# A change to a kernel

A Trainium2 kernel in raw Bass. Each change is traced through the code before it is run; then its result is given, and at the end why.

## The inputs

From the reference program:

~~~python
D_MODEL = 1024
BATCH = 1
SEQ = 1024
DEPTH = 1
CHUNK = 64
N_MIXERS = 2
D_FF = 2816
N_Q_HEADS = 16
N_KV_HEADS = 4
HEAD_DIM = 64
GQA_GROUP = N_Q_HEADS // N_KV_HEADS
Q_DIM = N_Q_HEADS * HEAD_DIM
KV_DIM = N_KV_HEADS * HEAD_DIM
QKV_DIM = Q_DIM + 2 * KV_DIM
WINDOW = 128
WINDOW_CHUNKS = WINDOW // CHUNK
N_PREV_CHUNKS = WINDOW_CHUNKS - 1
KEY_SPAN = WINDOW_CHUNKS * CHUNK
EXPAND = 2
D_INNER = EXPAND * D_MODEL
SSM_HEAD_DIM = 64
SSM_HEADS = D_INNER // SSM_HEAD_DIM
SSM_GROUPS = 8
HEADS_PER_GROUP = SSM_HEADS // SSM_GROUPS
D_STATE = 128
CONV_WIDTH = 4
CONV_DIM = D_INNER + 2 * SSM_GROUPS * D_STATE
IN_PROJ_DIM = D_INNER + CONV_DIM + SSM_HEADS
DT_MIN = 0.001
DT_MAX = 0.1
NORM_EPS = 1e-6
kernel_name = "hybrid_swa_sink_mamba2_macaron"
_drawn_inputs = setup_inputs
def setup_inputs(seed: int = 0) -> dict:
    key = jax.random.key(seed)
    ks = iter(jax.random.split(key, 40))
    n_attn = (DEPTH + N_MIXERS - 1) // N_MIXERS
    n_ssm = (DEPTH + N_MIXERS - 2) // N_MIXERS
    f32 = jnp.float32
    def nrm(shape, fan_in):
        return jax.random.normal(next(ks), shape, f32) * fan_in ** -0.5
    def gain(shape):
        return 1.0 + 0.02 * jax.random.normal(next(ks), shape, f32)
    def small(shape, s=0.01):
        return s * jax.random.normal(next(ks), shape, f32)
    x = jax.random.normal(next(ks), (BATCH, SEQ, D_MODEL), f32)
    u = jax.random.uniform(next(ks), (n_ssm, SSM_HEADS), f32)
    dt0 = jnp.exp(u * (math.log(DT_MAX) - math.log(DT_MIN)) + math.log(DT_MIN))
    dt_bias = dt0 + jnp.log(-jnp.expm1(-dt0))
    a_log = jnp.log(jax.random.uniform(next(ks), (n_ssm, SSM_HEADS), f32, 1.0, 16.0))
    return {
        "x": x,
        "ffn1_norm": gain((DEPTH, D_MODEL)),
        "ffn1_w_gate": nrm((DEPTH, D_MODEL, D_FF), D_MODEL),
        "ffn1_w_up": nrm((DEPTH, D_MODEL, D_FF), D_MODEL),
        "ffn1_w_down": nrm((DEPTH, D_FF, D_MODEL), D_FF),
        "mix_norm": gain((DEPTH, D_MODEL)),
        "ffn2_norm": gain((DEPTH, D_MODEL)),
        "ffn2_w_gate": nrm((DEPTH, D_MODEL, D_FF), D_MODEL),
        "ffn2_w_up": nrm((DEPTH, D_MODEL, D_FF), D_MODEL),
        "ffn2_w_down": nrm((DEPTH, D_FF, D_MODEL), D_FF),
        "attn_w_qkv": nrm((n_attn, D_MODEL, QKV_DIM), D_MODEL),
        "attn_b_qkv": small((n_attn, QKV_DIM)),
        "attn_sinks": small((n_attn, N_Q_HEADS), 0.5),
        "attn_w_o": nrm((n_attn, Q_DIM, D_MODEL), Q_DIM),
        "attn_b_o": small((n_attn, D_MODEL)),
        "ssm_w_in": nrm((n_ssm, D_MODEL, IN_PROJ_DIM), D_MODEL),
        "ssm_conv_w": nrm((n_ssm, CONV_WIDTH, CONV_DIM), CONV_WIDTH),
        "ssm_conv_b": small((n_ssm, CONV_DIM)),
        "ssm_dt_bias": dt_bias,
        "ssm_a_log": a_log,
        "ssm_d": gain((n_ssm, SSM_HEADS)),
        "ssm_norm": gain((n_ssm, D_INNER)),
        "ssm_w_out": nrm((n_ssm, D_INNER, D_MODEL), D_INNER),
        "final_norm": gain((D_MODEL,)),
    }
def setup_inputs(seed=0):
    import zlib
    import numpy as np
    out = dict(_drawn_inputs(seed))
    spreads = {}
    factors = {'ffn1_norm': 6.908,
     'mix_norm': 8.0,
     'ffn2_norm': 21.663,
     'attn_b_qkv': 5.3,
     'attn_sinks': 8.0,
     'attn_b_o': 46.32,
     'final_norm': 8.441}
    for name, (base, spread) in spreads.items():
        noise = np.random.default_rng([zlib.crc32(name.encode()), seed]).standard_normal(out[name].shape)
        drawn = base * np.exp(spread * noise) if base else spread * noise
        out[name] = __import__('jax').numpy.asarray(drawn.astype(out[name].dtype))
    for name, factor in factors.items():
        out[name] = (out[name] * factor).astype(out[name].dtype)
    return out
~~~

## The kernel

This version passes the check below. Parts that the changes do not touch are left out, as marked.

~~~python
from contextlib import ExitStack
import concourse.bass as bass
from concourse import mybir
P = 128
T, D, F = 1024, 1024, 2816
TT, KD = T // P, D // P
HALF = 512
GROUP = 2 * P
GROUPS = F // GROUP
HEADS, KV_HEADS, DH, CHUNK = 16, 4, 64, 64
KV_DIM = KV_HEADS * DH
EPS = 1e-6
RING = 4
# ... lines 14 to 17 left out
A11, A12, S2, S3, S1, A22, S4, A21 = range(8)
PRODUCTS = 7
# ... lines 20 to 37 left out
N_FFN1, N_MIX, N_FFN2, N_FINAL = 0, TT, 2 * TT, 3 * TT
N_FFN = [N_FFN1, N_FFN2]
QKV_TILES = [("v", 0, 0), ("v", 1, 0)] + [t for i in range(2)
                                          for t in [("k", i, 0)] + [("q", i, e) for e in range(4)]]
# ... lines 42 to 49 stand in the diff
    return (0, 5) if group < 4 else (4, 5)
def qkv_done(n):
    half, j = divmod(n, 12)
# ... lines 53 to 73 stand in the diff
def trunk(nc, x, ffn1_norm, ffn1_w_gate, ffn1_w_up, ffn1_w_down, mix_norm, ffn2_norm,
          ffn2_w_gate, ffn2_w_up, ffn2_w_down, w_qkv, b_qkv, sinks, w_o, b_o, final_norm, out):
    ctx = ExitStack()
    base = -(-nc.sbuf_base // 64) * 64
    def at(name, kb, shape, dt=F32, skip=0):
        return nc.alloc_sbuf_tensor_at(name, shape, dt, offset=base + kb * KB + skip)
    x_res = at("x_res", 0, [P, TT, D])
    hT = at("hT", 32, [P, 2, 2, KD, HALF], F32R)
    w = at("w", 96, [P, 6, 2, KD * P], F32R)
# ... lines 83 to 89 left out
    hn = at("hn", 192, [P, 4, D])
# ... lines 91 to 93 left out
    norm_w = at("norm_w", 208, [P, D])
    q_T = {key: at(f"q_T{key[0]}{key[1]}", 96 + 8 * slot, [P, HALF // CHUNK, 4, CHUNK])
           for key, slot in Q_SLOT.items()}
    forms = at("forms", 32, [P, PRODUCTS, 2, 4, HALF], F32R)
    stage = [at("stage_g", 144, [P, KD, GROUP]), at("stage_u", 152, [P, KD, GROUP])]
    early = [[168, 172], [176, 180], [160, 164]]
    low, high = [[0, 4], [8, 12]], [[16, 20], [24, 28]]
    slot_kb = [early + low + high, early + high + low]
    slot = [[[at(f"slot{q}{k}{m}", slot_kb[q][k][m], [P, 2, 4, P], F32R) for m in range(2)]
# ... lines 103 to 109 stand in the diff
    buf = [at(f"buf{b}", 192 + 2 * b, [P, HALF]) for b in range(7)]
    down_w = [at(f"down_w{r}", kb, [P, GROUPS, HALF]) for r, kb in enumerate((32, 96, 118, 152))]
    B11, B21, B12, B22 = range(4)
    a_ring = [at(f"a_ring{r}", 64 + 4 * r if r < 4 else 158 + 4 * r, [P, 2, HALF], F32R) for r in range(SPLITS)]
    a_raw = [at(f"a_raw{r}", (64 + 4 * r if r < 4 else 158 + 4 * r) + 2, [P, HALF]) for r in range(SPLITS)]
    b_ring = [at(f"b_ring{r}", 80 + 4 * r if r < 4 else 166 + 4 * r, [P, 2, HALF], F32R) for r in range(SPLITS)]
    junk_mix = at("junk_mix", 140, [P, D])
    ident = at("ident", 212, [P, P])
    v_bias = at("v_bias", 212, [P, KV_DIM], skip=512)
# ... lines 119 to 131 left out
    with ctx:
        def sem(name):
            return ctx.enter_context(nc.semaphore(name))
        def bank(name):
            return ctx.enter_context(nc.psum_tensor(name, [P, HALF], F32))
        banks = [bank(f"bank{n}") for n in range(8)]
        x_loaded = [sem(f"x_loaded{t}") for t in range(TT)]
        spilled = [sem(f"spilled{t}") for t in range(TT)]
# ... lines 140 to 171 left out
        square_done = sem("square_done")
        var_done = sem("var_done")
# ... lines 174 to 181 stand in the diff
        turned = sem("turned")
        hT_hi_done = sem("hT_hi_done")
# ... lines 184 to 199 left out
        pv_done = sem("pv_done")
# ... lines 201 to 206 left out
        def nth(i, per, start):
            return i * per + start
# ... lines 209 to 214 stand in the diff
                engine.wait_ge(down_full, 28 * q + 4 * p + 4)
            else:
# ... lines 217 to 219 left out
        def _(sp):
            def row_of(vector):
                return vector.rearrange("(o n) -> o n", o=1).broadcast_to([P, D])
            def load_norm(vector, norms_before):
                if norms_before:
                    sp.wait_ge(hn_done, norms_before)
# ... lines 226 to 231 left out
            def load_x(source, t):
                sp.dma_start(x_res[:, t, :], source[t * P:(t + 1) * P, :]).then_inc(x_loaded[t], 16)
            def spill_x(t):
                sp.wait_ge(ring_free, RING + (R_O + O_UNITS if t < 4 else R_O + 2 * O_UNITS - 2 * (TT - 1 - t)))
                sp.dma_start(x_mid[t * P:(t + 1) * P, :], x_res[:, t, :]).then_inc(spilled[t], 16)
            def load_down_w(q, r, c):
                two, dh = [(0, 0), (1, 0), (0, 1), (1, 1)][r]
                g = slice(4 * c, min(4 * c + 4, GROUPS))
                rows = downs[q].rearrange("(g two p) n -> two p g n", two=2, p=P)
# ... lines 241 to 292 left out
            def feed_forward(q, source):
# ... lines 294 to 297 left out
                before = steps_before(q, GROUPS - 1)
# ... lines 299 to 385 left out
            for n in range(TT - 1):
                t = tile_of(N_FINAL + n)
                sp.wait_ge(hn_done, N_FINAL + n + 1)
                sp.dma_start(out[t * P:(t + 1) * P, :], hn[:, n % 4, :]).then_inc(stored[n % 4], 16)
            t = tile_of(N_FINAL + TT - 1)
            for dh in range(2):
                sp.wait_ge(last_finished, dh + 1)
                cols = slice(dh * HALF, (dh + 1) * HALF)
                sp.dma_start(out[t * P:(t + 1) * P, cols], hn[:, (TT - 1) % 4, cols]).then_inc(stored[(TT - 1) % 4], 16)
            for s in range(4):
                sp.wait_ge(stored[s], 16 * (TT // 4 + (1 if s == (TT - 1) % 4 else 0)))
        @block.gpsimd
        def _(pool):
            pool.memset(ident[:, :], 0.0).then_inc(ident_ready, 1)
# ... lines 400 to 429 stand in the diff
                pool.wait_ge(hn_done, N_MIX + t + 1)
                pool.tensor_tensor(x_res[:, t, :], x_res[:, t, :], b_o_row[:, :], ALU.add).then_inc(b_o_added, 1)
            pool.memset(v_at[0:64, 0, :], 0.0).then_inc(v_zeroed, 1)
            for b in range(32):
# ... lines 434 to 436 left out
                    pool.wait_ge(probs_zeroed, b + 1 if b < 8 else b - 5)
# ... lines 438 to 445 stand in the diff
                mm = None
                for n, ((w_hi, w_lo), (m_hi, m_lo)) in enumerate(parts):
                    for v, (lhs, rhs) in enumerate(((w_hi, m_hi), (w_hi, m_lo), (w_lo, m_hi))):
                        mm = pe.matmul(psum, lhs, rhs, start=(first and n == 0 and v == 0),
                                       stop=(last and n == len(parts) - 1 and v == 2),
                                       skip_group_check=True)
                return mm
            def columns(slot_, half, ks):
# ... lines 454 to 492 stand in the diff
                    pe.wait_ge(hidden_done, 4 * GROUPS * q + (1 if p == 4 else 2))
                three_passes(banks[m if p in (0, 1, 4, 5) else 2 + m][:, :],
                             [((slot[q][b][m][:, 0, kt, :], slot[q][b][m][:, 1, kt, :]),
                               (forms[:, FORM_AT[form], 0, kt, :], forms[:, FORM_AT[form], 1, kt, :]))
                              for kt in range(4)], p % 2 == 0, p % 2 == 1).then_inc(gate_up_done, 1)
            def gate_up_step(q, i, g0, k, m, first=False):
                others = others_before(q, g0)
# ... lines 500 to 506 stand in the diff
                    pe.wait_ge(hidden_done, 4 * GROUPS * q + (3 if k == 0 else 4))
                elif k == 0:
                    pe.wait_ge(hidden_done if m else silu_done, nth(i, 4, 4 * (GROUPS * q + g0)))
                elif k == 1:
                    pe.wait_ge(block_summed, nth(i, 6, 6 * others - 1 + m))
                elif k in (2, 4, 6):
                    pe.wait_ge(part_copied, nth(i, 6, 6 * others + k - 1 + m))
                elif k in (3, 5):
                    pe.wait_ge(block_summed, nth(i, 6, 6 * others + k - 2 + m))
                three_passes(banks[y_bank if k in (1, 3, 5) else x_bank][:, :],
                             [((slot[q][k][m][:, 0, kt, :], slot[q][k][m][:, 1, kt, :]),
                               (forms[:, k, 0, kt, :], forms[:, k, 1, kt, :])) for kt in range(4)],
                             k in (0, 1, 3), k in (1, 5, 6)).then_inc(gate_up_done, 1)
            def group(q, i, g0):
# ... lines 521 to 553 stand in the diff
            def down_tile(q, n, j):
                p, g = divmod(n, GROUPS)
                r = n % SPLITS
                rows = slice(j * P, (j + 1) * P)
                if g == 0 and p >= 2:
                    pe.wait_ge(down_free, 28 * q + 4 * (p - 2) + j + 1)
                mm = three_passes(banks[4 * (1 - p % 2) + j][:, :],
                                  [((a_ring[r][:, 0, rows], a_ring[r][:, 1, rows]),
                                    (b_ring[r][:, 0, :], b_ring[r][:, 1, :]))],
                                  g == 0 and p in (0, 1, 3), g == GROUPS - 1 and p in (1, 5, 6))
                if g == GROUPS - 1:
                    mm.then_inc(down_full, 1)
                elif j == 3 and (n < LAST_STEPS or not q):
                    mm.then_inc(down_step, 1)
# ... lines 568 to 589 left out
            def turn(t):
                if t == 0:
                    pe.wait_ge(down_free, 24)
                elif t >= 2:
                    pe.wait_ge(hT_ready, t - 1)
                pe.wait_ge(hn_done, N_MIX + t + 1)
                for k in range(KD):
                    mm = pe.transpose(banks[2 * (t % 2) + k // 4][:, (k % 4) * P:(k % 4 + 1) * P],
# ... lines 598 to 604 stand in the diff
                if j == 0:
# ... lines 606 to 609 left out
                three_passes(banks[4 + r % RING][:, 0:KV_DIM],
# ... lines 611 to 613 left out
            def qk_unit(half, j, part=None):
# ... lines 615 to 619 left out
                mm = three_passes(banks[4 + r % RING][:, :], columns(QKV_SLOT[j % 3], half, ks),
                                  part != 1, part != 0)
                if part != 0:
                    mm.then_inc(ring_full, 1)
            def o_unit(half, n):
                g, rest = divmod(n, 8)
                j, dh = divmod(rest, 2)
                rows = slice(j * P, (j + 1) * P)
# ... lines 628 to 637 left out
            def scores(u):
# ... lines 639 to 642 left out
                for s in range(2):
                    rows = slice(64 * s, 64 * s + 64)
                    for cc in range(2):
                        c = 2 * (4 * half + j) + cc
                        for pair in range(2):
                            lhs = q_T[half, i][rows, 2 * j + cc, 2 * pair:2 * pair + 2, :].rearrange("p e q -> p (e q)")
                            col = (2 * cc + pair) * P
                            if c == 0:
                                for n in range(2):
                                    mm = pe.matmul(banks[s][:, col + 64 * n:col + 64 * n + 64], lhs,
                                                   k_T[rows, i, 0:64], start=True, stop=True)
                            else:
                                mm = pe.matmul(banks[s][:, col:col + P], lhs,
                                               k_T[rows, i, 64 * (c - 1):64 * (c + 1)], start=True, stop=True)
                    mm.then_inc(scores_done, 1)
            def turn_probs(u):
                for s in range(2):
# ... lines 660 to 665 left out
                    for block_ in range(4):
                        mm = pe.transpose(banks[2 + s][:, block_ * P:(block_ + 1) * P], probs[:, b % 4, block_, :], ident[:, :])
                    mm.then_inc(probs_turned, 1)
            def times_v(u):
                pe.wait_ge(v_split_done, u + 1)
                for s in range(2):
                    pe.wait_ge(probs_T_ready, 2 * u + s + 1)
                    for cc in range(2):
                        cols = slice(cc * 256, (cc + 1) * 256)
                        mm = three_passes(banks[2 + s][:, cols],
                                          [((v_split[:, 0, cc, :], v_split[:, 1, cc, :]),
                                            (probs_T_hi[:, s, cols], probs_T_lo[:, s, cols]))], True, True)
                    mm.then_inc(pv_done, 1)
# ... lines 679 to 685 left out
            pe.wait_ge(hT_ready, TT)
# ... lines 687 to 714 left out
            times_v(15)
# ... lines 716 to 723 stand in the diff
            def hi_of(stage_, slot_view):
                act.activation(slot_view, stage_, ACT.Copy).then_inc(proj_hi, 1)
            def square_to(m, dst):
# ... lines 727 to 730 left out
                act.activation(dst, x_res[:, tile_of(m), :], ACT.Square,
                               accum_out=stat[:, SS, m % 4:m % 4 + 1]).then_inc(square_done, 1)
            def root(m, tiles=1):
                act.wait_ge(var_done, m + tiles)
# ... lines 735 to 742 stand in the diff
                    act.wait_ge(ring_full, R_O + 2 * O_UNITS)
# ... lines 744 to 751 stand in the diff
                    if q and b < 2:
                        act.wait_ge(v_split_done, 16)
                    elif q and b == 2:
                        act.wait_ge(proj_ready, S_O + 16)
                    elif b == 3:
                        act.wait_ge(hn_done, N_FFN[q] + 6)
                        if q:
                            act.wait_ge(spilled[4], 16)
                            act.wait_ge(spilled[5], 16)
                    src = stage[m][:, 4 * (b % 2):4 * (b % 2) + 4, P * (b // 2):P * (b // 2) + P]
                    act.activation(slot[q][b][m][:, 0, :, :], src, ACT.Copy).then_inc(slot_hi, 1)
            def plain_silu(q, c):
                act.wait_ge(gate_up_done, steps_before(q, 1) - 16 + 4 * c + 3)
                act.wait_ge(hn_done, N_FFN[q] + (7 if c < 2 else 8))
                if q:
                    act.wait_ge(spilled[6 if c < 2 else 7], 16)
                act.activation(hidden_first[q][c][:, :], banks[2 * (c % 2)][:, :], ACT.Silu).then_inc(silu_done, 1)
            def slot_hi_of(q, i, g0, k, first=False):
                for m in range(2):
                    if k in (0, 1, 6):
                        act.wait_ge(gate_up_loaded, nth(i, 32, 32 * (GROUPS * q + g0 + 1)))
# ... lines 773 to 779 stand in the diff
                    else:
                        act.wait_ge(slot_sum, nth(i, 8, 8 * others_before(q, g0)
                                                  + (FIRST_SUM if first else SUM_BEFORE)[k] + m + 1))
                        src = raw[q][k][m][:, :, :]
                    act.activation(slot[q][k][m][:, 0, :, :], src, ACT.Copy).then_inc(slot_hi, 1)
            def copy_part(q, i, g0, c):
# ... lines 786 to 791 left out
                act.activation(buf[c][:, :], banks[m][:, :], ACT.Copy).then_inc(part_copied, 1)
# ... lines 793 to 796 left out
            def silu_last(q, i, g0):
# ... lines 798 to 800 left out
                act.activation(buf[6][:, :], banks[0][:, :], ACT.Silu).then_inc(silu_done, 1)
            def down_hi_of(q, n):
# ... lines 803 to 806 left out
                act.activation(a_ring[r][:, 0, :], a_raw[r][:, :], ACT.Copy).then_inc(down_hi, 1)
                src = [B11, B21, B11, B12, B12, B21, B22][p]
                if p in (0, 1, 6):
                    act.wait_ge(down_w_loaded[src][g // 4], 16 * (q + 1))
# ... lines 811 to 815 left out
                act.activation(b_ring[r][:, 0, :], down_w[src][:, g, :], ACT.Copy).then_inc(down_hi, 1)
# ... lines 817 to 849 left out
            def first_groups(q):
                m = N_FFN[q] + 4
                def square(j):
                    if q:
                        act.wait_ge(ring_free, RING + R_O + 2 * O_UNITS - 2 * (3 - j))
                        if j == 0:
                            act.wait_ge(pv_done, 32)
                    else:
                        act.wait_ge(x_loaded[tile_of(m + j)], 16)
                    square_to(m + j, hn[:, j, :])
                def his(first, last):
                    for v in range(first, last):
# ... lines 862 to 898 stand in the diff
                with act.Fori(0, GROUPS - 3) as i:
                    group(q, i, 2)
                group(q, 0, GROUPS - 1, last=True)
            act.wait_ge(started, 1)
            act.activation(stat[:, R0, 0:1], stat[:, RSTD, 0:1], ACT.Sqrt)
# ... lines 904 to 912 stand in the diff
                loads[n % 2] += 32 if QKV_TILES[n % 12][0] == "q" else 16
# ... lines 914 to 967 left out
            def exps(u):
                half, i, j = u // 8, u % 8 // 4, u % 4
                for s in range(2):
# ... lines 971 to 976 left out
                    first = [n for n in range(4) if u % 4 == 0 and u < 8 and n < 2]
# ... lines 978 to 1004 left out
            def take_outputs(u):
                half, i, j = u // 8, u % 8 // 4, u % 4
                for s in range(2):
                    b = 2 * u + s
                    rows = slice(64 * s, 64 * s + 64)
# ... lines 1010 to 1056 left out
                square_to(N_FFN2 + t, junk[:, :])
            root(N_FFN2, 4)
# ... lines 1059 to 1070 stand in the diff
            def square_final(n):
                act.wait_ge(down_free, 28 + 20 + n + 1)
# ... lines 1073 to 1075 left out
            root(N_FINAL)
# ... lines 1077 to 1088 left out
        def _(dve):
# ... lines 1090 to 1094 left out
            def lo_of(n, stage_, hi, lo):
                dve.wait_ge(proj_hi, n + 1)
                dve.tensor_tensor(lo, stage_, hi.bitcast(F32), ALU.subtract).then_inc(proj_ready, 1)
# ... lines 1098 to 1118 left out
            def normed(m, dst):
                dve.wait_ge(norm_w_loaded, 16 * (m // TT + 1))
                dve.wait_ge(rstd_done, m + 1)
                dve.scalar_tensor_tensor(out=dst, in0=x_res[:, tile_of(m), :], scalar=stat[:, RSTD, m % 4:m % 4 + 1],
                                         in1=norm_w[:, :], op0=ALU.mult, op1=ALU.mult).then_inc(hn_done, 1)
            def normed_form(q, j):
                m = N_FFN[q] + j
                if q and j < 4:
                    dve.wait_ge(spilled[tile_of(m)], 16)
                normed(m, h_of(q, m))
            def finish(n):
                m = N_FINAL + n
                dve.wait_ge(rstd_done, m + 1)
                dve.wait_ge(norm_w_loaded, 16 * (m // TT + 1))
                dve.wait_ge(stored[n % 4], 16 * (n // 4))
                for dh in range(2):
                    cols = slice(dh * HALF, (dh + 1) * HALF)
                    dve.scalar_tensor_tensor(out=hn[:, n % 4, cols], in0=x_res[:, tile_of(m), cols],
# ... lines 1137 to 1148 stand in the diff
                    src = stage[m][:, 4 * (b % 2):4 * (b % 2) + 4, P * (b // 2):P * (b // 2) + P]
                    dve.tensor_tensor(slot[q][b][m][:, 1, :, :], src, slot[q][b][m][:, 0, :, :].bitcast(F32),
                                      ALU.subtract).then_inc(slot_ready, 1)
            def plain_hidden(q, c):
                dve.wait_ge(silu_done, 4 * GROUPS * q + c + 1)
                dve.wait_ge(gate_up_done, steps_before(q, 1) - 16 + 4 * c + 4)
                h = hidden_first[q][c][:, :]
                dve.tensor_tensor(h, h, banks[2 * (c % 2) + 1][:, :], ALU.mult).then_inc(hidden_done, 1)
            def plain_sums(q, part):
                n = 4 * GROUPS * q
# ... lines 1159 to 1166 stand in the diff
                    dve.wait_ge(hidden_summed, n + 1)
                    dve.tensor_tensor(buf[2][:, :], buf[0][:, :], h11[:, :], ALU.subtract).then_inc(hidden_summed, 1)
                    dve.wait_ge(hidden_summed, n + 3)
                    dve.tensor_tensor(buf[3][:, :], h12[:, :], buf[2][:, :], ALU.subtract).then_inc(hidden_summed, 1)
            def slot_sums(q, i, g0, k, first=False):
                n = GROUPS * q + g0
                sums = 8 * others_before(q, g0)
                for m in range(2):
                    b11, b12 = stage[m][:, 0:4, 0:P], stage[m][:, 0:4, P:GROUP]
                    b21, b22 = stage[m][:, 4:8, 0:P], stage[m][:, 4:8, P:GROUP]
                    dve.wait_ge(gate_up_loaded, nth(i, 32, 32 * (n + 1)))
                    if not first:
                        dve.wait_ge(gate_up_done, nth(i, 14, steps_before(q, g0 - 1) + 2 * k + m + 1))
# ... lines 1180 to 1186 stand in the diff
                            dve.wait_ge(buf_stored[BUF_OF[form]], 16 * n)
                    if k == 3:
                        src, src2, op = b22, b12, ALU.subtract
                    elif k == 2:
                        dve.wait_ge(slot_sum, nth(i, 8, sums + SUM_BEFORE[S3] + m + 1))
                        src, src2, op = raw[q][3][m][:, :, :], b11, ALU.add
                    elif k == 4:
                        src, src2, op = b12, b11, ALU.subtract
                    else:
                        dve.wait_ge(slot_sum, nth(i, 8, sums + SUM_BEFORE[S2] + m + 1))
                        src, src2, op = b21, raw[q][2][m][:, :, :], ALU.subtract
                    dve.tensor_tensor(raw[q][k][m][:, :, :], src, src2, op).then_inc(slot_sum, 1)
            def slot_lo_of(q, i, g0, k, first=False):
                for m in range(2):
                    dve.wait_ge(slot_hi, nth(i, 14, slots_before(q, g0) + (FIRST_BEFORE if first else HI_BEFORE)[k] + m + 1))
                    if k in (0, 1, 6):
                        src = stage[m][:, 0 if k == 0 else 4:4 if k == 0 else 8, P if k == 6 else 0:GROUP if k == 6 else P]
                    else:
                        src = raw[q][k][m][:, :, :]
                    dve.tensor_tensor(slot[q][k][m][:, 1, :, :], src, slot[q][k][m][:, 0, :, :].bitcast(F32),
                                      ALU.subtract).then_inc(slot_ready, 1)
            def sum_block(q, i, g0, c, m):
# ... lines 1209 to 1211 left out
                dve.tensor_tensor(buf[b][:, :], buf[b][:, :], banks[2 + m][:, :], ALU.add).then_inc(block_summed, 1)
            def hidden(q, i, g0, c):
# ... lines 1214 to 1219 left out
                else:
                    dve.wait_ge(gate_up_done, nth(i, 14, steps_before(q, g0) + 14))
                    dve.tensor_tensor(buf[6][:, :], buf[6][:, :], banks[1][:, :], ALU.mult).then_inc(hidden_done, 1)
            def hidden_sums(q, i, g0):
                n = GROUPS * q + g0
                dve.wait_ge(hidden_done, nth(i, 4, 4 * n + 3))
                dve.tensor_tensor(buf[0][:, :], buf[3][:, :], buf[5][:, :], ALU.add).then_inc(hidden_summed, 1)
# ... lines 1227 to 1234 left out
            def down_lo_of(q, n):
                r = n % SPLITS
                p, g = divmod(n, GROUPS)
                src = down_w[[B11, B21, B11, B12, B12, B21, B22][p]][:, g, :]
# ... lines 1239 to 1244 left out
            def down_sum(q, kind, g):
                before = 4 * GROUPS * q
                if kind == "T3":
                    dve.wait_ge(down_w_loaded[B12][g // 4], 16 * (q + 1))
                    dve.wait_ge(down_w_loaded[B22][g // 4], 16 * (q + 1))
                    to, src, op = B12, (B22, B12), ALU.subtract
                elif kind == "T2":
                    dve.wait_ge(down_w_summed, before + 2 * g + 1)
                    dve.wait_ge(down_ready, 2 * STEPS * q + 2 * (g + 1))
                    to, src, op = B11, (B12, B11), ALU.add
                elif kind == "T4":
                    dve.wait_ge(down_w_summed, before + 2 * GROUPS)
                    dve.wait_ge(down_ready, 2 * STEPS * q + 2 * (GROUPS + g + 1))
                    to, src, op = B21, (B21, B11), ALU.subtract
                else:
                    dve.wait_ge(down_ready, 2 * STEPS * q + 2 * (3 * GROUPS + g + 1))
                    to, src, op = B12, (B22, B11), ALU.subtract
# ... lines 1262 to 1315 left out
            def first_groups(q, before):
                m = N_FFN[q] + 4
                def los(first, last):
                    for v in range(first, last):
                        form_lo_of(q, v)
                def scale(j):
                    rstd(m + j)
# ... lines 1323 to 1368 stand in the diff
                with dve.Fori(0, GROUPS - 3) as i:
                    group(q, i, 2)
                group(q, 0, GROUPS - 1, last=True)
# ... lines 1372 to 1388 left out
            for j in range(4):
# ... lines 1390 to 1396 stand in the diff
            for cc in range(2):
# ... lines 1398 to 1401 left out
            def norm_back(t):
                for h in range(2):
                    dve.wait_ge(hT_hi_done, 2 * t + h + 1)
                    rows = slice((t % 4) * P, (t % 4 + 1) * P)
# ... lines 1406 to 1409 left out
            def take_v(half, j):
                r = R_QKV + half * QKV_UNITS + j
                dve.wait_ge(ring_full, r + 1)
                dve.tensor_tensor(v_at[:, 2 * (4 * half + j) + 1, :], banks[4 + r % RING][:, 0:KV_DIM],
                                  v_bias[:, :], ALU.add).then_inc(ring_free, 1)
            def take_qk(half, j):
# ... lines 1416 to 1418 left out
                src = banks[4 + r % RING][:, :]
# ... lines 1420 to 1620 left out
~~~

## The check

Each version is built for the chip and then run in the instruction-level simulator with its race detector on. The run must end, and the outputs must be finite and agree with the reference within bounds. A version can fail by a data race, a semaphore race, a deadlock, NaN or inf, wrong values, a read of memory that it has not written, or a refusal by the build. The simulator fills memory that was never written with NaN and refuses most reads of bytes that still belong to an earlier tile.

## Change 1, to the kernel above

~~~diff
--- before.py
+++ after.py
@@ -42,8 +42,10 @@
 QKV_SLOT = [1, 3, 5]
 Q_SLOT = {(0, 0): 4, (0, 1): 0, (1, 0): 2, (1, 1): 4}
 SPLIT_AHEAD = [[16], [17], [18], [19, 20], [21], [22], [23], []]
-UNITS = 32
-PAIR_UNITS = [S3, S2, S1]
+FORMS = 32
+TURNED = 16
+SUM_FORMS = [S2, S3, S1, S4]
+FORMS_FOR = {A11: 8, A12: 8, S2: 20, S3: 24, S1: 28, A22: 16, S4: 32}
 def o_slots(group):
     if group % 2 == 0:
         return 1, 3
@@ -53,21 +55,21 @@
     return R_QKV + half * QKV_UNITS + (4 if j < 2 else 4 + j - 1)
 def tile_of(m):
     return (m + 4) % TT if m < N_MIX or m >= N_FINAL else m % TT
-def unit_of(v):
+def form_of(v):
     if v < 8:
         return v // 4, v % 4
     if v < 16:
         return (A21, A22)[v % 2], (v - 8) // 2
-    return (PAIR_UNITS[(v - 16) % 3], (v - 16) // 3) if v < 28 else (S4, v - 28)
+    return SUM_FORMS[(v - 16) // 4], v % 4
 def steps_before(q, g0):
     return 14 * (GROUPS * q + g0) + 2 * (q + 1)
 def slots_before(q, g0):
     return 14 * (GROUPS * q + g0) - 6 * (q + 1)
 def others_before(q, g0):
     return (GROUPS - 1) * q + g0 - 1
-def unit_bank(q, v):
+def turn_bank(q, v):
     return 2 + v % 2 if q and v < 8 else 4 + v % 4
-def unit_before(q, v):
+def turned_before(q, v):
     if q and v < 8:
         return v - 2 if v >= 2 else None
     return v - 4 if v >= (12 if q else 4) else None
@@ -103,7 +105,7 @@
              for k in range(PRODUCTS)] for q in range(2)]
     raw = [[[at(f"raw{q}{k}{m}", slot_kb[q][k][m] + 2, [P, 4, P]) for m in range(2)]
             for k in range(PRODUCTS)] for q in range(2)]
-    nat = at("nat", 184, [P, 4, HALF])
+    s2_raw = at("s2_raw", 184, [P, 4, HALF])
     FORM_AT = [A11, A12, S2, S3, S1, A22, S4, S4]
     hidden_first = [[at(f"hidden_first{q}{b}", slot_kb[q][4][0] + 2 * b, [P, HALF]) for b in range(4)] for q in range(2)]
     junk = at("junk", 184, [P, D])
@@ -174,8 +176,9 @@
         root_done = sem("root_done")
         rstd_done = sem("rstd_done")
         hn_done = sem("hn_done")
-        nat_done = sem("nat_done")
         form_turned = sem("form_turned")
+        form_kept = sem("form_kept")
+        form_summed = sem("form_summed")
         form_hi = sem("form_hi")
         form_ready = sem("form_ready")
         last_finished = sem("last_finished")
@@ -209,6 +212,14 @@
         def h_of(q, m):
             j = m - N_FFN[q]
             return x_res[:, tile_of(m), :] if j < 4 else hn[:, j - 4, :]
+        def kept(q, form, j):
+            return x_res[:, tile_of(N_FFN[q] + j), form * HALF:(form + 1) * HALF]
+        def form_raw(q, form, j):
+            if form == S2:
+                return s2_raw[:, j, :]
+            return kept(q, A12, j) if form == S4 else hn[:, j, 0:HALF] if form == S3 else hn[:, j, HALF:D]
+        def form_summed_at(q, form, j):
+            return 16 * q + (8 if form in (S1, S4) else 0) + 2 * j + (2 if form in (S2, S4) else 1)
         def down_consumed(engine, q, n):
             p, g = divmod(n, GROUPS)
             if g == GROUPS - 1:
@@ -400,30 +411,6 @@
             pool.wait_ge(ident_ready, 1)
             pool.affine_select(out=ident[:, :], in_=ident[:, :], compare_op=ALU.not_equal, fill=1.0,
                                base=0, pattern=[[-1, P]], channel_multiplier=1).then_inc(ident_ready, 1)
-            def natural_sums(q, j):
-                n = 16 * q + 4 * j
-                h1, h2 = h_of(q, N_FFN[q] + j), h_of(q, N_FFN[q] + 4 + j)
-                def unit_free(u):
-                    if u >= 4:
-                        pool.wait_ge(form_turned, UNITS * q + 16 + u - 3)
-                unit_free(3 * j)
-                pool.tensor_tensor(nat[:, 3 * j % 4, :], h1[:, 0:HALF], h2[:, 0:HALF], ALU.subtract
-                                   ).then_inc(nat_done, 1)
-                pool.wait_ge(nat_done, n + 1)
-                unit_free(3 * j + 1)
-                s2 = nat[:, (3 * j + 1) % 4, :]
-                pool.tensor_tensor(s2, h2[:, HALF:D], nat[:, 3 * j % 4, :], ALU.subtract).then_inc(nat_done, 1)
-                unit_free(3 * j + 2)
-                pool.tensor_tensor(nat[:, (3 * j + 2) % 4, :], h2[:, 0:HALF], h2[:, HALF:D], ALU.add
-                                   ).then_inc(nat_done, 1)
-                pool.wait_ge(nat_done, n + 2)
-                pool.tensor_tensor(h1[:, HALF:D], h1[:, HALF:D], s2, ALU.subtract).then_inc(nat_done, 1)
-            def first_forms(q):
-                pool.wait_ge(hn_done, N_FFN[q] + TT)
-                pool.wait_ge(form_turned, UNITS * q + 8)
-                for j in range(4):
-                    natural_sums(q, j)
-            first_forms(0)
             pool.wait_ge(b_o_loaded, 16)
             pool.wait_ge(turned, TT)
             for t in range(TT):
@@ -438,8 +425,6 @@
                 pool.tensor_tensor(probs[:, b % 4], probs[:, b % 4],
                                    soft_inv[:, b % 4, :].rearrange("p (j o) -> p j o", o=1).broadcast_to([P, 4, P]),
                                    ALU.mult).then_inc(probs_ready, 1)
-            pool.wait_ge(pv_done, 32)
-            first_forms(1)
         @block.tensor
         def _(pe):
             def three_passes(psum, parts, first, last):
@@ -454,39 +439,31 @@
                 return [((w_k[:, slot_, 0, k, :], w_k[:, slot_, 1, k, :]),
                          (hT[:, half, 0, k, :], hT[:, half, 1, k, :]))
                         for k in ks]
-            def turn_unit(q, v):
-                form, j = unit_of(v)
-                m1, m2 = N_FFN[q] + j, N_FFN[q] + 4 + j
-                before = unit_before(q, v)
-                if before is not None:
-                    pe.wait_ge(form_ready, UNITS * q + before + 1)
+            def turn_block(q, v):
+                form, j = form_of(v)
+                m = N_FFN[q] + (4 + j if form in (A21, A22) else j)
+                before = turned_before(q, v)
+                if before is not None and before < 8:
+                    pe.wait_ge(form_kept, 8 * q + before + 1)
+                elif before is not None:
+                    pe.wait_ge(form_ready, FORMS * q + before + 1)
+                    pe.wait_ge(form_summed, form_summed_at(q, S2, (before - 8) // 2))
                 elif q and v == 0:
                     pe.wait_ge(o_ready, 32)
                 elif q and v == 8:
                     pe.wait_ge(ring_free, RING + R_O + 2 * O_UNITS)
                 if v == 0 and not q:
                     pe.wait_ge(ident_ready, 2)
-                if form in PAIR_UNITS:
-                    k = PAIR_UNITS.index(form)
-                    pe.wait_ge(nat_done, 16 * q + 4 * j + k + 1)
-                    src = nat[:, (3 * j + k) % 4, :]
-                elif form == S4:
-                    pe.wait_ge(nat_done, 16 * q + 4 * j + 4)
-                    src = h_of(q, m1)[:, HALF:D]
-                elif form in (A21, A22):
-                    pe.wait_ge(hn_done, m2 + 1)
-                    src = h_of(q, m2)[:, 0:HALF] if form == A21 else h_of(q, m2)[:, HALF:D]
-                else:
-                    pe.wait_ge(hn_done, m1 + 1)
-                    src = h_of(q, m1)[:, form * HALF:(form + 1) * HALF]
+                pe.wait_ge(hn_done, m + 1)
+                half = 0 if form in (A11, A21) else HALF
                 for k in range(4):
-                    mm = pe.transpose(banks[unit_bank(q, v)][:, k * P:(k + 1) * P], src[:, k * P:(k + 1) * P],
-                                      ident[:, :])
+                    mm = pe.transpose(banks[turn_bank(q, v)][:, k * P:(k + 1) * P],
+                                      h_of(q, m)[:, half + k * P:half + (k + 1) * P], ident[:, :])
                 mm.then_inc(form_turned, 1)
             def plain_step(q, p, m):
                 form, b = PLAIN[p]
                 pe.wait_ge(slot_ready, slots_before(q, 1) - 8 + 2 * b + m + 1)
-                pe.wait_ge(form_ready, UNITS * q + [4, 8, 8, 8, 16, 16, 16, 16][p])
+                pe.wait_ge(form_ready, FORMS * q + [4, 8, 8, 8, 16, 16, 16, 16][p])
                 if p == 0 and q:
                     pe.wait_ge(exp_done, 32)
                 if p in (4, 6):
@@ -500,7 +477,7 @@
                 x_bank, y_bank = m, 2 + m
                 if first:
                     pe.wait_ge(slot_ready, slots_before(q, 1) + FIRST_BEFORE[k] + m + 1)
-                    pe.wait_ge(form_ready, UNITS * q + (16 if k in (A11, A12, A22) else 32 if k == S4 else 28))
+                    pe.wait_ge(form_ready, FORMS * q + FORMS_FOR[k])
                 else:
                     pe.wait_ge(slot_ready, nth(i, 14, slots_before(q, g0) + LO_BEFORE[k] + m + 1))
                 if k in (0, 1) and first:
@@ -521,33 +498,25 @@
                 for k in range(PRODUCTS):
                     for m in range(2):
                         gate_up_step(q, i, g0, k, m)
-            def units(q, first, last):
+            def blocks(q, first, last):
                 for v in range(first, last):
-                    turn_unit(q, v)
+                    turn_block(q, v)
             def first_groups(q):
-                for p in range(2):
+                plain_step(q, 0, 0)
+                plain_step(q, 0, 1)
+                plain_step(q, 1, 0)
+                plain_step(q, 1, 1)
+                blocks(q, 8, 10)
+                plain_step(q, 2, 0)
+                blocks(q, 10, 12)
+                plain_step(q, 2, 1)
+                blocks(q, 12, 14)
+                plain_step(q, 3, 0)
+                blocks(q, 14, 16)
+                plain_step(q, 3, 1)
+                for p in range(4, 8):
                     for m in range(2):
                         plain_step(q, p, m)
-                plain_step(q, 2, 0)
-                units(q, 8, 12)
-                plain_step(q, 2, 1)
-                units(q, 12, 14)
-                plain_step(q, 3, 0)
-                units(q, 14, 16)
-                plain_step(q, 3, 1)
-                plain_step(q, 4, 0)
-                plain_step(q, 4, 1)
-                units(q, 16, 19)
-                plain_step(q, 5, 0)
-                units(q, 19, 22)
-                plain_step(q, 5, 1)
-                plain_step(q, 6, 0)
-                units(q, 22, 25)
-                plain_step(q, 6, 1)
-                plain_step(q, 7, 0)
-                units(q, 25, 28)
-                plain_step(q, 7, 1)
-                units(q, 28, 32)
                 for k in range(PRODUCTS):
                     for m in range(2):
                         gate_up_step(q, 0, 1, k, m, True)
@@ -598,7 +567,7 @@
                                       hn[:, t % 4, k * P:(k + 1) * P], ident[:, :])
                 mm.then_inc(turned, 1)
             for v in range(8):
-                turn_unit(0, v)
+                turn_block(0, v)
             feed_forward(0, turn)
             def v_unit(half, j):
                 r = R_QKV + half * QKV_UNITS + j
@@ -716,8 +685,8 @@
             for n in range(8, 32):
                 o_unit(1, n)
                 if n in (14, 17, 20, 23):
-                    turn_unit(1, 2 * ((n - 14) // 3))
-                    turn_unit(1, 2 * ((n - 14) // 3) + 1)
+                    turn_block(1, 2 * ((n - 14) // 3))
+                    turn_block(1, 2 * ((n - 14) // 3) + 1)
             feed_forward(1, None)
         @block.scalar
         def _(act):
@@ -735,8 +704,16 @@
                 act.activation(stat[:, R0, m % 4:m % 4 + tiles], stat[:, RVAR, m % 4:m % 4 + tiles],
                                ACT.Sqrt).then_inc(root_done, tiles)
             def form_hi_of(q, v):
-                form, j = unit_of(v)
-                act.wait_ge(form_turned, UNITS * q + v + 1)
+                form, j = form_of(v)
+                if v < 8:
+                    act.wait_ge(form_kept, 8 * q + v + 1)
+                    src = kept(q, form, j)
+                elif v < TURNED:
+                    act.wait_ge(form_turned, TURNED * q + v + 1)
+                    src = banks[turn_bank(q, v)][:, :]
+                else:
+                    act.wait_ge(form_summed, form_summed_at(q, form, j))
+                    src = form_raw(q, form, j)
                 if q and v == 0:
                     act.wait_ge(ring_full, R_O + O_UNITS)
                 if q and v == 8:
@@ -744,8 +721,14 @@
                 if v == 28:
                     act.wait_ge(gate_up_done, steps_before(q, 1) - 2)
                 act.activation(forms[:, FORM_AT[form], 0, :, j * P:(j + 1) * P],
-                               banks[unit_bank(q, v)][:, :].rearrange("p (k c) -> p k c", k=4), ACT.Copy
-                               ).then_inc(form_hi, 1)
+                               src.rearrange("p (k c) -> p k c", k=4), ACT.Copy).then_inc(form_hi, 1)
+            def keep(q, v):
+                act.wait_ge(form_turned, TURNED * q + v + 1)
+                act.activation(kept(q, *form_of(v)), banks[turn_bank(q, v)][:, :], ACT.Copy).then_inc(form_kept, 1)
+            def keep_and_split(q, first, last):
+                for v in range(first, last):
+                    keep(q, v)
+                    form_hi_of(q, v)
             def plain_hi(q, b):
                 for m in range(2):
                     act.wait_ge(gate_up_loaded, 32 * (GROUPS * q + 1))
@@ -773,7 +756,7 @@
                         if not first:
                             act.wait_ge(gate_up_done, nth(i, 14, steps_before(q, g0 - 1) + 2 * k + m + 1))
                         elif k == 6:
-                            act.wait_ge(form_turned, UNITS * (q + 1))
+                            act.wait_ge(form_ready, FORMS * (q + 1))
                         else:
                             act.wait_ge(gate_up_done, steps_before(q, 1) - 16 + 2 * (4 + k) + m + 1)
                         src = stage[m][:, 0 if k == 0 else 4:4 if k == 0 else 8, P if k == 6 else 0:GROUP if k == 6 else P]
@@ -862,37 +845,35 @@
                         form_hi_of(q, v)
                 plain_hi(q, 0)
                 if not q:
-                    his(4, 8)
+                    keep_and_split(q, 3, 8)
                 plain_hi(q, 1)
                 square(0)
                 square(1)
                 root(m)
+                plain_hi(q, 2)
                 root(m + 1)
-                plain_hi(q, 2)
                 square(2)
+                root(m + 2)
                 his(8, 10)
-                root(m + 2)
                 plain_hi(q, 3)
                 square(3)
                 his(10, 12)
                 root(m + 3)
-                his(12, 14)
                 plain_silu(q, 0)
-                his(14, 16)
+                his(12, 16)
                 plain_silu(q, 1)
-                his(16, 19)
+                his(16, 24)
                 slot_hi_of(q, 0, 1, 0, True)
-                his(19, 22)
+                plain_silu(q, 2)
                 slot_hi_of(q, 0, 1, 1, True)
-                plain_silu(q, 2)
-                his(22, 28)
+                his(24, 28)
                 plain_silu(q, 3)
                 slot_hi_of(q, 0, 1, 2, True)
                 slot_hi_of(q, 0, 1, 3, True)
+                his(28, 32)
                 slot_hi_of(q, 0, 1, 6, True)
                 slot_hi_of(q, 0, 1, 5, True)
-                his(28, 32)
-                act.wait_ge(nat_done, 16 * (q + 1))
+                act.wait_ge(form_ready, FORMS * q + FORMS_FOR[S1])
                 group(q, 0, 1, first=True)
             def feed_forward(q):
                 first_groups(q)
@@ -904,9 +885,10 @@
             for j in range(4):
                 act.wait_ge(x_loaded[tile_of(j)], 16)
                 square_to(j, junk[:, :])
+                if j >= 2:
+                    keep_and_split(0, j - 2, j - 1)
                 root(j)
-            for v in range(4):
-                form_hi_of(0, v)
+            keep_and_split(0, 2, 3)
             feed_forward(0)
             loads = [0, 0]
             def hi_qkv(n):
@@ -1059,12 +1041,10 @@
             take_outputs(15)
             hi_wo(12)
             hi_wo(13)
-            for v in range(4):
-                form_hi_of(1, v)
+            keep_and_split(1, 0, 4)
             hi_wo(14)
             hi_wo(15)
-            for v in range(4, 8):
-                form_hi_of(1, v)
+            keep_and_split(1, 4, 8)
             feed_forward(1)
             for n in range(SPLITS, 72):
                 down_hi_of(1, n)
@@ -1137,12 +1117,31 @@
                                              scalar=stat[:, RSTD, m % 4:m % 4 + 1], in1=norm_w[:, cols],
                                              op0=ALU.mult, op1=ALU.mult).then_inc(last_finished, 1)
             def form_lo_of(q, v):
-                form, j = unit_of(v)
-                dve.wait_ge(form_hi, UNITS * q + v + 1)
+                form, j = form_of(v)
+                dve.wait_ge(form_hi, FORMS * q + v + 1)
+                if v < 8:
+                    src = kept(q, form, j)
+                else:
+                    src = banks[turn_bank(q, v)][:, :] if v < TURNED else form_raw(q, form, j)
                 rows = slice(j * P, (j + 1) * P)
-                dve.tensor_tensor(forms[:, FORM_AT[form], 1, :, rows],
-                                  banks[unit_bank(q, v)][:, :].rearrange("p (k c) -> p k c", k=4),
+                dve.tensor_tensor(forms[:, FORM_AT[form], 1, :, rows], src.rearrange("p (k c) -> p k c", k=4),
                                   forms[:, FORM_AT[form], 0, :, rows].bitcast(F32), ALU.subtract).then_inc(form_ready, 1)
+            def form_sums(q, j):
+                a21, a22 = banks[turn_bank(q, 8 + 2 * j)][:, :], banks[turn_bank(q, 9 + 2 * j)][:, :]
+                dve.wait_ge(form_kept, 8 * q + j + 1)
+                dve.wait_ge(form_turned, TURNED * q + 8 + 2 * j + 2)
+                dve.tensor_tensor(form_raw(q, S3, j), kept(q, A11, j), a21, ALU.subtract).then_inc(form_summed, 1)
+                dve.wait_ge(form_summed, form_summed_at(q, S3, j))
+                if q and j == 0:
+                    dve.wait_ge(pv_done, 32)
+                dve.tensor_tensor(form_raw(q, S2, j), a22, form_raw(q, S3, j), ALU.subtract).then_inc(form_summed, 1)
+            def form_last_sums(q, j):
+                dve.wait_ge(form_summed, form_summed_at(q, S2, j))
+                dve.tensor_tensor(form_raw(q, S1, j), kept(q, A11, j), form_raw(q, S2, j), ALU.add
+                                  ).then_inc(form_summed, 1)
+                dve.wait_ge(form_kept, 8 * q + 4 + j + 1)
+                dve.tensor_tensor(form_raw(q, S4, j), kept(q, A12, j), form_raw(q, S2, j), ALU.subtract
+                                  ).then_inc(form_summed, 1)
             def plain_lo(q, b):
                 for m in range(2):
                     dve.wait_ge(slot_hi, slots_before(q, 1) - 8 + 2 * b + m + 1)
@@ -1159,8 +1158,7 @@
                 h11, h12, h21, h22 = hidden_first[q]
                 if part == 0:
                     dve.wait_ge(hidden_done, n + 4)
-                    dve.wait_ge(nat_done, 16 * (q + 1))
-                    dve.wait_ge(form_turned, UNITS * q + 16)
+                    dve.wait_ge(form_ready, FORMS * q + FORMS_FOR[S1])
                     dve.tensor_tensor(buf[0][:, :], h21[:, :], h22[:, :], ALU.add).then_inc(hidden_summed, 1)
                     dve.tensor_tensor(buf[4][:, :], h11[:, :], h21[:, :], ALU.subtract).then_inc(hidden_summed, 1)
                 else:
@@ -1180,7 +1178,7 @@
                     elif k in (2, 3):
                         dve.wait_ge(gate_up_done, steps_before(q, 1) - 16 + 2 * (4 + k) + m + 1)
                     elif k == 5:
-                        dve.wait_ge(form_turned, UNITS * (q + 1))
+                        dve.wait_ge(form_ready, FORMS * (q + 1))
                     else:
                         dve.wait_ge(hidden_summed, 4 * n)
                         for form in (A11, A12, A22):
@@ -1323,46 +1321,50 @@
                     normed_form(q, 4 + j)
                 plain_lo(q, 0)
                 if not q:
-                    los(4, 8)
+                    los(3, 8)
                 plain_lo(q, 1)
                 before(0)
                 variance(m)
                 before(1)
                 variance(m + 1)
                 scale(0)
+                plain_lo(q, 2)
                 before(2)
                 scale(1)
                 before(3)
-                plain_lo(q, 2)
                 variance(m + 2)
+                scale(2)
                 los(8, 10)
-                scale(2)
+                form_sums(q, 0)
                 plain_lo(q, 3)
+                los(10, 12)
+                form_sums(q, 1)
                 variance(m + 3)
-                los(10, 12)
                 scale(3)
-                los(12, 14)
                 plain_hidden(q, 0)
-                los(14, 16)
+                los(12, 16)
+                form_sums(q, 2)
+                form_sums(q, 3)
                 plain_hidden(q, 1)
-                los(16, 19)
+                los(16, 24)
                 slot_lo_of(q, 0, 1, 0, True)
-                los(19, 22)
+                plain_hidden(q, 2)
                 slot_lo_of(q, 0, 1, 1, True)
-                plain_hidden(q, 2)
-                los(22, 28)
+                for j in range(4):
+                    form_last_sums(q, j)
+                los(24, 28)
                 plain_hidden(q, 3)
                 slot_sums(q, 0, 1, 3, True)
                 slot_sums(q, 0, 1, 2, True)
                 plain_sums(q, 0)
-                slot_sums(q, 0, 1, 5, True)
                 slot_lo_of(q, 0, 1, 2, True)
                 plain_sums(q, 1)
                 slot_lo_of(q, 0, 1, 3, True)
+                los(28, 32)
                 slot_lo_of(q, 0, 1, 6, True)
+                slot_sums(q, 0, 1, 5, True)
                 slot_lo_of(q, 0, 1, 5, True)
                 slot_sums(q, 0, 1, 4, True)
-                los(28, 32)
                 group(q, 0, 1, first=True)
             def feed_forward(q, before):
                 first_groups(q, before)
@@ -1390,7 +1392,7 @@
                 variance(j)
                 rstd(j)
                 normed_form(0, j)
-            for v in range(4):
+            for v in range(3):
                 form_lo_of(0, v)
             feed_forward(0, lambda j: None)
             dve.wait_ge(bias_loaded, 8 * 16)
~~~

### Trace

1. Hunks in order.
   - Constants: `FORMS = 32`, `TURNED = 16`, `SUM_FORMS`, `FORMS_FOR`. `unit_of`, `unit_bank` and `unit_before` become `form_of`, `turn_bank` and `turned_before`.
   - `nat` becomes `s2_raw` (184 KB, 8 KB). `nat_done` goes; `form_kept` and `form_summed` arrive.
   - New helpers: `kept`, `form_raw`, `form_summed_at`.
   - Pool: `natural_sums` and its waits go.
   - PE: `turn_block` turns 16 blocks per q instead of 32; `first_groups` is reordered.
   - ACT: `keep` copies PSUM to x_res; `form_hi_of` gets new sources; order and waits change.
   - DVE: `form_sums`, `form_last_sums`, new sources in `form_lo_of`, new order and waits.

2. Algebra. S3 = A11 − A21. S2 = A22 − S3 = A21 + A22 − A11. S1 = A11 + S2 = A21 + A22. S4 = A12 − S2. These match the removed pool sums, now taken after transposition, which is linear. `form_of(16..19)` is S2, 20..23 S3, 24..27 S1, 28..31 S4, so `FORMS_FOR` 20, 24, 28, 32 covers each, and 8 and 16 cover A12 and A22.

3. Semaphore counts. `form_summed` gets 2 per `form_sums` and 2 per `form_last_sums`, so 16 per q. `form_summed_at(0,S3,0)`=1, `(0,S2,3)`=8, `(0,S1,0)`=9, `(0,S4,3)`=16. All increments are on DVE in that order. `form_kept` gets 8 per q and `form_turned` 16 per q, each from one engine in v order.

4. PSUM reuse, q=0. Blocks 4..7 reuse banks of 0..3 after `form_kept` 1..4. Block 8 (bank 4) waits `form_kept` ≥ 5. Block 12 waits `form_ready` ≥ 9 and `form_summed` ≥ 2; block 15 waits 12 and 4. Those are the hi, lo and sum readers. For q=1, v<8 alternates banks 2 and 3 behind `form_kept`, and v=8 waits for all `ring_free`. `plain_step(1,2,m)` writes banks 2 and 3 after `form_ready` ≥ 40, later than the last keep.

5. Could ACT and DVE read one bank together? The Trainium skill's PSUM page says two engines on one bank and quadrant collide, reads included. `form_sums(q,0)` follows `los(8,10)`, whose `form_hi` waits mean ACT has finished both banks; `form_sums(q,1)` follows `los(10,12)`, and 2 and 3 follow `los(12,16)`. No overlap. Each sum has one PSUM input, as a VectorE instruction needs.

6. x_res overwritten by `kept`. `keep` waits `form_turned` ≥ v+1, so PE has read that half; the other half is disjoint. In q=1 the tile was spilled before `normed_form` wrote it. S4 lands in place on kept A12: its readers were `form_hi_of(4..7)` on ACT, which DVE awaited through `form_hi`, and DVE's own earlier lo reads, which the `form_summed` wait for S2 of the same j covers, since that later DVE increment follows them.

7. hn overwritten by S3 (left) and S1 (right). `form_sums` waits `form_turned` ≥ 8+2j+2, so both A21 and A22 of that tile have been turned. S1 follows S2 of the same j. Next, `buf[0..6]` alias 192–206 KB, over S3 and S1. `plain_sums` and ACT's `group(first)` wait `form_ready` ≥ 28, reached after the lo of the last S1 block. The half at 206 KB lies under no buf.

8. Slots over kept. For q=0, kept tiles 4..7 are 16–32 KB: slots k=5 and 6. For q=1, tiles 0..3 are 0–16 KB, again k=5 and 6. `slot_hi_of` k=6 and `slot_sums` k=5 wait `form_ready` ≥ 32(q+1), after the last S4 read. Plain slot 3 and `hidden_first` use the other 16 KB, under the `hn_done` waits.

9. `s2_raw`: junk (184–188) was last written by squares whose `square_done` DVE consumed. For q=1, `pv_done` ≥ 32 stands before the first S2. S4 and A21 share forms index 6; v=28 waits gate_up_done 14, after plain step 6.

10. Deadlock, start of q=0. ACT keeps v=0 inside j=2, needing normed 0 and so root 0, already issued; v=1 needs root 1, issued. PE block 7 needs `form_kept` 4, given by `keep_and_split(0,3,8)`, which needs nothing after it.

11. Deadlock, middle. ACT: root(m), `plain_hi` 2, root(m+1), square 2, root(m+2), his 8–10, `plain_hi` 3, square 3, his 10–12, root(m+3), silu 0. DVE: scale 0, `plain_lo` 2, scale 1, variance m+2, scale 2, los 8–10, sums 0, `plain_lo` 3, los 10–12, sums 1, variance m+3, scale 3. PE blocks 8–10 need hn_done 5; 10–12 need 6; 12–14 need 7 and sums 0; 14–16 need 8 and sums 1. `plain_step(3,0)` needs `plain_lo` 3, which precedes los 10–12, and ACT's `plain_hi` 3 needs hn_done 6 from scale 1. No cycle.

12. Deadlock, end. `plain_hidden` 0 and 1 precede los 16–24, so PE's p=4 and p=6 (hidden_done 1, 2) run. `slot_hi` k=0 waits gate_up_done 9 and 10. his 24–28 wait `form_last_sums`, which stands before los 24–28. his 28–32 precede `slot_hi` 6; los 28–32 precede `slot_lo` 6; `slot_sums` 5 then feeds `slot_hi` 5. Hi and lo still run 0,1,2,3,6,5 and sums 3,2,5,4, so `FIRST_BEFORE` and `FIRST_SUM` hold.

13. q=1: `plain_lo(2)` now precedes `before(2)`. ACT's `plain_hi` 2 needs root(m), `proj_ready` and loads. If the hidden w_o lo work precedes `before(0)`, as the final o_units suggest, nothing there waits on `before(2)`. Square 2 needs `before(2)`, and block 8 needs `before(3)`; both precede los 8–10.

14. Pool removal: its next accesses wait `turned` ≥ TT and `hn_done`. Left-out SP reloads of x_res and stage cannot be checked; slots k=5 and 6 occupy the kept bytes well past the last kept read.

15. Weighing: no fault emerges. The riskiest new access is `buf` and slots 5 and 6 over the raw forms, closed by `form_ready` ≥ `FORMS_FOR[S1]` and ≥ `FORMS * (q + 1)`. The residual risk is in unseen SP and mixer lines. The forecast is a pass.

Verdict before the run: it passes the check (chance of passing: 83 in 100).

### Result

The version read memory that it had not written, or went out of bounds.

~~~text
RuntimeError: Attempt to read data for sbuf tensor raw020_102 (id: 59) accessed memory that's potentially conflicting with
  - slot020_74 (line 81, 
~~~

## Trying a fix

The message, cut after the second tensor's name, says that a read of `raw020_102` touches bytes that now belong to `slot020_74`. For q=0, k=2, m=0, the slot covers 160 to 164 KB and the raw tile 162 to 164 KB, exactly the slot's lo plane. `slot_lo_of` for k=2 therefore destroys the raw sum. `slot_sums` for k=5 reads `raw[q][2][m]`, and change 1 moved it behind that lo write. It must run before lo 2, yet after `los(28, 32)`, because slot 5 lies on the kept S4 data. Restoring only its old position would make it wait for a later `form_ready`, a deadlock. Both calls must therefore precede lo 2. `slot_sums` k=2 reads `raw[q][3]` before lo 3, so that place is sound.

~~~diff
--- before.py
+++ after.py
@@ -1358,10 +1358,10 @@
                 slot_sums(q, 0, 1, 2, True)
                 plain_sums(q, 0)
+                los(28, 32)
+                slot_sums(q, 0, 1, 5, True)
                 slot_lo_of(q, 0, 1, 2, True)
                 plain_sums(q, 1)
                 slot_lo_of(q, 0, 1, 3, True)
-                los(28, 32)
                 slot_lo_of(q, 0, 1, 6, True)
-                slot_sums(q, 0, 1, 5, True)
                 slot_lo_of(q, 0, 1, 5, True)
                 slot_sums(q, 0, 1, 4, True)
~~~

Sum 5 now reads the raw S2 weights intact and still follows the last S4 read. ACT reaches `his(28, 32)` needing only sums 3 and 2, the S4 sums and `gate_up_done` 14 for q=0, none of which needs lo 2. Sum order 3, 2, 5, 4 and lo order 2, 3, 6, 5 stay, so counts hold. The remaining risk is a hidden race in left-out lines, since the failed run stopped early. A pass is likely. Chance of passing: 81 in 100.

The patched version passed the check.

The pass confirms that both moved calls cure the fault; the patched version was not run on a chip. The forecast's "needing only sums 3 and 2, the S4 sums and `gate_up_done` 14" is false: `plain_silu(q, 3)`, ahead of `his(28, 32)`, waits for 15 at q=0. That wait does not need lo 2 either. Lo 2 and 3 can no longer run before the last S4 lo work. The pair could also stand directly after `slot_sums` 2.

## Why change 1 failed

The rule, that overlaid bytes must be read before the overwrite, comes from the code's offsets. The first kernel kept it by program order: the k=5 sum stood ahead of lo 2, and its `slot_sum` wait proves only that the raw sum was once produced.

A chip would be harmed (not run): on the Vector engine's in-order queue the sum subtracts the small residual of the k=2 weight sum, and product 5 is wrong.

The trace in hindsight. Step 12 went wrong: "Hi and lo still run 0,1,2,3,6,5 and sums 3,2,5,4, so `FIRST_BEFORE` and `FIRST_SUM` hold." The sentence is right about the counts, but it compared each sequence only with itself, and the step took correct counts for correct data. The order between the sequences had changed.

Step 8 examined the same moved `slot_sums` k=5, but only for the bytes it writes, over the kept tiles; its source operand was never traced. Step 1 put the moved line under "new order and waits" without naming it. Step 15's "no fault emerges" and its forecast of a pass are false. Step 8's demand that this sum follow the last S4 read does hold, and it is why the patched version moves `los(28, 32)` as well.

To carry over. When a reordering moves an instruction past another on the same engine, check each operand it reads against overlaid buffers that the passed instruction writes, and each that it writes against those that the passed instruction reads or writes; a semaphore count showing that the operand was produced does not show that it still exists.
